# A change to a kernel

A Trainium2 kernel in raw Bass. Each change is traced through the code before it is run; then its result is given, and at the end why.

## The inputs

From the reference program:

~~~python
D_MODEL = 1024
BATCH = 1
SEQ = 512
DEPTH = 2
CHUNK = 64
Q_BLOCK = 128
RMS_EPS = 1e-6
ROPE_THETA = 500000.0
MLA_ROPE_THETA = 10000.0
MACARON_WEIGHT = 0.5
N_MOD = 9
D_FF = 2816
FOX_HEADS = 8
FOX_HD = 64
FOX_GATE_BIAS = 3.0
DSA_HEADS = 8
DSA_HD = 64
DSA_ROT = DSA_HD // 4
IDX_HEADS = 4
IDX_HD = 64
IDX_ROT = IDX_HD // 4
DSA_TOPK_MAX = 256
MLA_HEADS = 8
MLA_NOPE = 128
MLA_ROPE = 64
MLA_V = 128
MLA_Q_LORA = 384
MLA_KV_LORA = 256
MLA_DOWN = MLA_Q_LORA + MLA_KV_LORA + MLA_ROPE
HYB_SIZES = (FOX_HEADS * FOX_HD, FOX_HEADS * FOX_HD, FOX_HEADS * FOX_HD, FOX_HEADS,
             DSA_HEADS * DSA_HD, DSA_HEADS * DSA_HD, DSA_HEADS * DSA_HD,
             IDX_HEADS * IDX_HD, IDX_HEADS, IDX_HD)
HYB_IN = sum(HYB_SIZES)
HYB_OUT = FOX_HEADS * FOX_HD + DSA_HEADS * DSA_HD
N_EVEN = (DEPTH + 1) // 2
N_ODD = DEPTH // 2
D_FF_2 = 4 * D_MODEL
EPS = 1e-6
NEG_BIG = -1e30
M_HEADS = 4
M_DIM = D_MODEL // 16
M_WIDTH = M_HEADS * M_DIM
M_CONV = 4
M_CHUNK = 128
def setup_inputs(seed=0):
    out = dict(first_inputs(seed))
    for name, value in second_inputs(seed + 1).items():
        if name != "x":
            out[name + "_2"] = value
    return out
def setup_inputs(seed=0):
    import zlib
    import numpy as np
    out = dict(_drawn_inputs(seed))
    spreads = {}
    factors = {'norm_g': 5.083,
     'fox_b_f': 3.504,
     'mla_q_norm': 8.0,
     'mla_kv_norm': 8.0,
     'mlstm_norm_g_2': 8.0,
     'diff_q_norm_g_2': 7.515,
     'diff_k_norm_g_2': 7.57,
     'diff_subln_g_2': 4.37,
     'hgrn_lb_param_2': 3.283,
     'hgrn_norm_g_2': 8.0}
    for name, (base, spread) in spreads.items():
        noise = np.random.default_rng([zlib.crc32(name.encode()), seed]).standard_normal(out[name].shape)
        drawn = base * np.exp(spread * noise) if base else spread * noise
        out[name] = __import__('jax').numpy.asarray(drawn.astype(out[name].dtype))
    for name, factor in factors.items():
        out[name] = (out[name] * factor).astype(out[name].dtype)
    return out
~~~

## The kernel

This version passes the check below. Parts that the changes do not touch are left out, as marked.

~~~python
import math
from contextlib import ExitStack
import numpy as np
import concourse.bass as bass
from concourse import mybir
F32 = mybir.dt.float32
F32R = mybir.dt.float32r
I32 = mybir.dt.int32
U32 = mybir.dt.uint32
ALU = mybir.AluOpType
ACT = mybir.ActivationFunctionType
AX = mybir.AxisListType
P = 128
T = 512
NB = T // P
# ... lines 16 to 33 left out
DIFF_H = 4
# ... lines 35 to 52 left out
COFF2, NCONST2 = _offsets(CONSTS2)
# ... lines 54 to 65 left out
        for ch, per in chains:
# ... lines 67 to 77 left out
class Chain:
    def __init__(self, eng, sem):
        self.eng, self.sem, self.n = eng, sem, 0
        self.it, self.per, self.base = None, 0, 0
    def enter(self, per):
        self.base, self.per = self.n, per
# ... lines 84 to 87 left out
    def __call__(self, ins):
        self.n += 1
        ins.then_inc(self.sem, 1)
        self.eng.wait_ge(self.sem, self.n if self.it is None else self.it * self.per + self.n)
# ... lines 92 to 95 left out
        self.cut = 0
# ... lines 97 to 100 left out
        self.wo = False
        self.seen = {}
    def got(self, name, n=1):
        self.seen[name] = self.seen.get(name, 0) + n
        self.eng.wait_ge(self.sems(name), self.seen[name])
# ... lines 106 to 129 left out
XQ, XK, XO, AQ, AK, HQ, HF, HG, GI, GF, XV, AV, HV, SP = 0, 2, 4, 6, 10, 14, 16, 18, 20, 21, 22, 24, 28, 30
def build(nc, x, small, consts, consts2, pos, adab, w, out):
    with ExitStack() as ctx:
        sems = {}
        def s(name):
            if name not in sems:
                sems[name] = ctx.enter_context(nc.semaphore(name))
            return sems[name]
        place = {}
# ... lines 139 to 147 left out
        big = sb("big", [P, 32, T])
        wk = sb("wk", [P, 6, T])
        tabs = sb("tabs", [P, 4, T])
        ring = sb("ring", [P, RING, SLAB])
        S = sb("S", [P, 2, T])
        E = sb("E", [P, 4, T])
        ET = sb("ET", [P, 2, T])
        ada_in = sb("ada_in", [P, 2, DC * 256])
# ... lines 156 to 172 left out
        row_of = sb("row_of", [P, 8], F32R)
        u_lo = over("u_lo", [P, DC, T], "u")
        Z = nc.alloc_sbuf_tensor_at("Z", [P, 4, T], F32, offset=place["rt"])
# ... lines 176 to 181 left out
        big_r = over("big_r", [P, 32, T], "big")
# ... lines 183 to 185 left out
        cst2 = ada_in[:, :, :].rearrange("p a b -> p (a b)")
        gate_raw = cst2[:, NCONST2:NCONST2 + 64 * DEPTH].rearrange("p (l f c j) -> p l f c j", l=DEPTH, f=2, j=4)
        gate_flat = cst2[:, NCONST2:NCONST2 + 64 * DEPTH].rearrange("p (l i) -> p l i", l=DEPTH)
        gate_w = nc.alloc_sbuf_tensor_at("gate_w", [P, DEPTH, GATE_W], F32R, offset=place["ada_in"] + 4 * (NCONST2 + P))
        def gate_weights(l, c):
            return gate_w[:, l, 4 * c:4 * c + P]
        LP = [ctx.enter_context(nc.psum_tensor(f"LP{i}", [P, 2, T], F32)) for i in range(2)]
        XBS = ctx.enter_context(nc.psum_tensor("XB", [P, 4, T], F32))
# ... lines 194 to 201 stand in the diff
            return selw[:, 21 - i:21 - i + rows]
        def halves_of(i):
            return sel40[0:40, i * P:(i + 1) * P]
        def qk_rows(i, r=slice(0, 40)):
            return big[r, 26 + i, :]
        def qk_parts(i, r=slice(0, 40)):
# ... lines 208 to 214 stand in the diff
        def memory_step(n):
            return n % 2, n // 2
        def gate_row(i):
            return big[0:4, (GI, GF)[i], :] if i < 2 else tmp[0:4, (i - 2) // 2, T * (i % 2):T * (i % 2) + T]
        def gate_rest(i):
            return big[32 * i:32 * i + 4, 27 + i, :]
        RQ, RKV = tabs[:, 0, :], tabs[:, 1, :]
        def latent_root(i, b=0, n=NB):
            return st[:, 16 + 4 * i + b:16 + 4 * i + b + n]
        def latent_high(c):
            return big_r[:, KN + c, :] if c < CKV else kv_high[:, c - CKV, :]
        def latent_squares(c):
            return Z[:, c, :] if c < 4 else tmpf[:, 1024:1536]
        AD = tmp[:, :, :].rearrange("p a (b t) -> p (a b) t", t=T)
        OD = [tabs[:, 0:3, :].rearrange("p a b -> p (a b)").rearrange("p (j t) -> p j t", j=2),
              wk[:, 0:3, :].rearrange("p a b -> p (a b)").rearrange("p (j t) -> p j t", j=2)]
        def cc(name, a=0, n=None):
            t, (o, wd) = (cst, COFF[name]) if name in COFF else (cst2, COFF2[name])
            return t[:, o + a:o + (wd if n is None else a + n)]
        rt4 = st[:, 54:58]
        R = tabs[:, 3, :]
# ... lines 236 to 265 left out
        def blk(b):
            return slice(b * P, (b + 1) * P)
        def half(i):
            return slice(64 * (i % 2), 64 * (i % 2) + 64)
# ... lines 270 to 275 left out
        def ffn_order(up, down, ada, more=0):
# ... lines 277 to 292 left out
        for name, n, width, _, two in ORDER:
# ... lines 294 to 337 left out
        def first_ada(eng, a):
            if a < FIRST:
                eng.wait_ge(s(f"ada_first{a}"), 16)
            else:
                eng.wait_ge(s(f"ada_in{a % 2}"), 16)
# ... lines 343 to 345 left out
        def _(sp):
            pl = Place(sp, s)
            def load_ada(a, it):
# ... lines 349 to 354 left out
                sp.dma_start(ada_in[:, a % 2, :], src).then_inc(s(f"ada_in{a % 2}"), 16)
# ... lines 356 to 378 left out
            for name, n, width, _, _ in ORDER:
                n_ada = beside(pl, name)
                if name == consts2_at:
                    sp.wait_ge(s("ada_summed"), N_ADA)
                    sp.dma_start(cst2[:, 0:NCONST2], consts2).then_inc(s("const2_in"), 16)
# ... lines 384 to 408 left out
        def _(pe):
            pl = Place(pe, s)
            def mm(o, lhsT, rhs, start=True, stop=True):
                return pe.matmul(o, lhsT=lhsT, rhs=rhs, start=start, stop=stop)
# ... lines 413 to 496 left out
            def fill_heads(n, times):
                if times and pl.head + n // NB > 1:
                    pe.wait_ge(s("o_taken"), pl.head + n // NB - 1)
# ... lines 500 to 576 left out
            def diff_attention(l, score, val, beside):
                n_units = DIFF_H * NB
                u0, p0, h0 = 2 * l * n_units, pl.prob, pl.head
                for n in range(n_units + 3):
# ... lines 581 to 597 left out
                    if n >= 3:
                        i = n - 3
                        hh, qb = divmod(i, NB)
                        if qb == 0 and h0 + hh >= 2:
                            pe.wait_ge(s("o_taken"), h0 + hh - 1)
# ... lines 603 to 632 left out
            def index_products(first):
# ... lines 634 to 636 left out
                for n in range(first, first + 2):
# ... lines 638 to 640 left out
                    mm(idx_bank(n), big[half(i), IQ + i // 2, blk(qb)],
                       big[half(i), IK, 0:(qb + 1) * P]).then_inc(s("idx_done"), 1)
# ... lines 643 to 677 left out
            def duo_attention(pairs, scores, val, beside=None, wide=False):
                n_steps = pairs * NB
                for n in range(n_steps + 3):
# ... lines 681 to 696 left out
                    if n >= 3:
                        k, (g, qb) = pl.duo + n - 3, divmod(n - 3, NB)
                        if qb == 0 and wide:
                            pe.wait_ge(s("o_taken"), pl.head + 2 * g)
                        elif qb == 0 and pl.head + g >= 2:
                            pe.wait_ge(s("o_taken"), pl.head + g - 1)
# ... lines 703 to 728 left out
            pe.wait_ge(s("o_taken"), pl.head)
# ... lines 730 to 787 left out
            pe.wait_ge(s("o_taken"), pl.head)
# ... lines 789 to 792 left out
            for l in range(DEPTH):
# ... lines 794 to 899 left out
                def memory_scores(n):
                    cp, b = memory_step(n)
                    if n >= 2:
                        pe.wait_ge(s("ms_ready"), u0 + n - 1)
                    for j in range(2):
                        last = mm(LP[(n + 1) % 2][:, j, 0:T - b * P], big[half(j), XK + cp, blk(b)],
                                  big[half(j), XQ + cp, b * P:T])
                    last.then_inc(s("mqk_done"), 1)
# ... lines 908 to 911 left out
                def beside_maps(n):
# ... lines 913 to 925 left out
                    if n == 16:
                        pe.wait_ge(s("em_taken"), l + 1)
                        pl.got("conv_silu", 4)
                        memory_scores(0)
# ... lines 930 to 933 left out
                diff_attention(l, diff_score, lambda hh, b: av[:, b, blk(hh)], beside_maps)
                def weighted(n):
                    cp, b = memory_step(n)
                    pe.wait_ge(s("ms_ready"), u0 + n + 1)
                    sn = (S, ET)[n % 2]
                    for j in range(2):
                        hh = 2 * cp + j
                        mm(XB[cp][half(j), b * P:T], xv[:, b, 64 * hh:64 * hh + 64], sn[:, j, 0:T - b * P],
                           start=b == 0, stop=b == NB - 1)
                    for j in range(2):
                        rows = slice(32 * (2 * cp + j), 32 * (2 * cp + j) + 32)
                        last = mm(XB[2][rows, b * P:T], cc("ones", 0, 32), sn[:, j, 0:T - b * P],
                                  start=b == 0, stop=b == NB - 1)
# ... lines 947 to 986 stand in the diff
                    slot, p = slab % RING, group % 2
                    high, rest = w_high(pl.cut + k, DC * 256), w_lo[:, slot, :]
                    if chunks[0] == 2:
                        pe.wait_ge(s(f"lin_taken{p}"), group // 2)
                        if BESIDE[pl.cut + k]:
                            pe.wait_ge(s("wo_cut"), wo_cuts(pl.cut + k))
                        else:
                            pe.wait_ge(s("w_cut"), normal_cuts(pl.cut + k))
                    for c in chunks:
                        u_high, u_rest = src(c)
                        for f in range(2):
                            o, cols = LP[p][:, f, :], slice(c * 256 + f * P, c * 256 + f * P + P)
                            mm(o, high[:, cols], u_high, start=c == 2, stop=False)
                            mm(o, rest[:, cols], u_high, start=False, stop=False)
# ... lines 1001 to 1007 stand in the diff
                last.then_inc(s("den_cols"), 1)
                out_products(0, range(5, DC))
                pl.got("num_squared")
                for b in range(NB):
                    for cp in range(2):
# ... lines 1013 to 1018 stand in the diff
                    for b in range(NB):
                        for j in range(2):
                            last = mm(XB[2 + cp][half(j), blk(b)], mem_col(cp, j, b).to_broadcast([P, 64]), cc("ident"))
                last.then_inc(s("num_spread"), 1)
                out_products(1, range(6, DC))
                out_products(0, range(2))
                out_products(1, range(2))
                for k in (2, 3):
                    out_products(k, (2, 3, 4, 5, 6, 7, 0, 1))
                pl.cut += WIDTH[f"wo{l}"][0]
                pl.slab += WIDTH[f"wo{l}"][0]
                pl.group += WIDTH[f"wo{l}"][0]
                pl.wo = True
# ... lines 1032 to 1036 left out
        def _(act):
            pl = Place(act, s)
            def f(o, i, fn, **kw):
                return act.activation(o, i, fn, **kw)
            def high(q, it=0):
# ... lines 1042 to 1046 left out
                f(used_part(q, w_high(q, width)), used_part(q, ring[:, slot, 0:width]), ACT.Copy).then_inc(s("w_high"), 1)
            def high_quarter(q, i):
# ... lines 1049 to 1051 left out
                f(quarter(w_high(q, width), i), quarter(ring[:, slot, :], i), ACT.Copy).then_inc(s("wo_high"), 1)
            def high_mixed(name, c, n=1):
                o = mixed_high(name, c)
                if n == 1:
                    f(o, u[:, c, :], ACT.Copy).then_inc(s("mix_high"), 1)
                else:
                    f(big_r[:, AV + c:AV + c + n, :], u[:, c:c + n, :], ACT.Copy).then_inc(s("mix_high"), n)
# ... lines 1059 to 1078 left out
            def high_input(dst, shift=None):
                for c in range(DC):
                    act.wait_ge(s("u_scaled"), pl.tu + c + 1)
                    if shift is None:
                        f(dst[:, c, :], u[:, c, :], ACT.Copy).then_inc(s("u_high"), 1)
# ... lines 1084 to 1087 left out
            def late_chunk(c, gains, twice):
                f(u_hi2[:, c, :], h[:, c, :], ACT.Copy, scale=gains[:, c:c + 1]).then_inc(s("u_high"), 1)
                if c >= 3:
                    act.wait_ge(s("sq_added"), pl.seen.get("sq_added", 0) + c - 2)
                f(square_home(c, True), h[:, c, :], ACT.Square).then_inc(s("h_squared"), 1)
                if twice:
                    if c >= 3:
                        act.wait_ge(s("second_added"), c - 2)
                    f(square_home(c, True, True), h[:, c, :], ACT.Square, scale=sp_("final_g", c)).then_inc(s("seconds"), 1)
# ... lines 1097 to 1104 left out
            def late_rms(gains, per=1, cut_at=(7,), twice=False):
# ... lines 1106 to 1118 left out
                f(rt4, XB[1][:, 0:NB], ACT.Sqrt, scale=1.0 / D, bias=cc("eps")).then_inc(s("rt_ready"), 1)
                pl.norm += 1
                if twice:
                    pl.got("second_mean")
                    f(mean4, mean4, ACT.Sqrt, bias=cc("eps")).then_inc(s("second_root"), 1)
            def hrms(per=1, cut_at=(7,)):
# ... lines 1125 to 1143 left out
                f(rt4, XB[1][:, 0:NB], ACT.Sqrt, scale=1.0 / D, bias=cc("eps")).then_inc(s("rt_ready"), 1)
# ... lines 1145 to 1166 left out
            def angles(k):
                for i in range(4) if k == DC - 1 else ():
                    pl.got("ang_ready")
                    f(tabs[:, i, :], big[:, ANGLES[i], :], ACT.Sin).then_inc(s("tab_ready"), 1)
            def diff_attention(l, beside):
                n_units = DIFF_H * NB
                u0, p0 = 2 * l * n_units, pl.prob
                for n in range(n_units + 2):
# ... lines 1175 to 1183 left out
                    if n >= 2:
# ... lines 1185 to 1188 left out
                        f(ET[:, i % 2, 0:W], XB[3][:, 0:W], ACT.Copy).then_inc(s("pt_done"), 1)
                    beside(n)
                pl.prob += n_units
            def duo_attention(pairs, beside=None, behind=None):
                n_steps = pairs * NB
                for n in range(n_steps + 2):
                    if n >= 2:
# ... lines 1196 to 1200 left out
                        f(pt[:, :, 0:W], LP[1][:, :, 0:W], ACT.Copy).then_inc(s("duo_pt"), 1)
# ... lines 1202 to 1222 left out
            def index_relus(first):
                for n in range(first, first + 2):
                    act.wait_ge(s("idx_done"), n + 1)
                    f(idx_bank(n), idx_bank(n), ACT.Relu, scale=0.125).then_inc(s("idx_relu"), 1)
            def hyb_take(k):
                g, c = pl.group + k, 2 * HYB_ORDER[k]
                act.wait_ge(s("lin_done"), pl.slab + k + 1)
                if c == IK:
# ... lines 1231 to 1236 left out
                    f(big[64:128, IK, :], o[0:64, :], ACT.Copy).then_inc(s(f"lin_taken{g % 2}"), 1)
# ... lines 1238 to 1240 left out
            def gates_and_index(k, it):
# ... lines 1242 to 1246 left out
                if k == 2:
                    pl.got("gate_abs")
                    f(hyb_row(2), hyb_row(2), ACT.Exp, scale=-1.0).then_inc(s("scalar_chain"), 1)
                    pl.got("scalar_chain")
                    f(gate_logs, hyb_row(2), ACT.Ln, bias=1.0).then_inc(s("gate_ln"), 1)
            def take_gates(first, banks):
                for i, bank in enumerate(banks):
                    act.wait_ge(s("cum_spread"), first + i + 1)
                    f(cum_tile(first + i), bank[:, :], ACT.Copy).then_inc(s("cum_taken"), 1)
# ... lines 1256 to 1280 left out
            def latent_square(k, it):
# ... lines 1282 to 1286 left out
                f(o, LP[(first + k) % 2][:, 0:n, :], ACT.Square).then_inc(s("latent_squared"), 1)
            def round_latents(k):
                act.wait_ge(s(f"lin_taken{(first + k) % 2}"), (first + k) // 2 + 1)
                for c in ((0, 1), (2, 3), (4,))[k]:
                    f(latent_high(c), big[:, c, :], ACT.Copy).then_inc(s("latent_high"), 1)
# ... lines 1292 to 1314 left out
            for l in range(DEPTH):
# ... lines 1316 to 1320 left out
                def squares_of(k, it):
                    k += 1
                    if 1 <= k < 5:
                        act.wait_ge(s("lin_done"), pl.slab + k)
                        c = 22 + 2 * ((k - 1) % 2)
                        f(big[:, c:c + 2, :], LP[(first + k) % 2][:, :, :], ACT.Square).then_inc(s("qk_squared"), 1)
                        c = AQ + 2 * k - 2
                        gains = sp_("qn", l) if k < 3 else key_gain(l)
                        f(big[:, c:c + 2, :], LP[(first + k) % 2][:, :, :], ACT.Copy, scale=gains)\
                            .then_inc(s(f"lin_taken{(first + k) % 2}"), 1)
                    if k == 1:
                        f(gate_rest(0), XB[2][64:68, :], ACT.Copy)
                        f(gate_rest(1), XB[2][96:100, :], ACT.Copy).then_inc(s("gates_moved"), 1)
# ... lines 1334 to 1346 left out
                def behind_slab(k):
                    if k == 2:
                        qk_root(0)
                    if k == 4:
                        pl.got("gate_abs")
                        f(gate_row(4), gate_row(4), ACT.Exp, scale=-1.0).then_inc(s("scalar_chain"), 1)
                        pl.got("scalar_chain")
                        f(gate_row(4), gate_row(4), ACT.Ln, bias=1.0).then_inc(s("gate_ln"), 1)
                        qk_root(1)
                    if k == 5:
                        slab_taken(k)
                        f(big[:, SP:SP + 2, :], big[:, HF:HF + 2, :], ACT.Sigmoid, scale=-1.0).then_inc(s("scalar_chain"), 1)
# ... lines 1359 to 1367 left out
                    if k == 7:
                        pl.got("em_log")
                        f(gate_row(0), gate_row(0), ACT.Exp, scale=-1.0).then_inc(s("em_rows"), 1)
# ... lines 1371 to 1386 left out
                def square_head(g, home):
                    act.wait_ge(s("o_taken"), o0 + g + 1)
                    f(home, u[:, 2 + g, :], ACT.Square).then_inc(s("mix_squared"), 1)
                def memory_exp(n):
# ... lines 1391 to 1394 left out
                    for j in range(2):
                        hh = 2 * cp + j
                        f(E[:, 2 * (n % 2) + j, 0:T - b * P], Z[:, hh, b * P:T], ACT.Exp,
                          bias=tokw[:, 4 * b + hh:4 * b + hh + 1]).then_inc(s("me_done"), 1)
                def beside_maps(n):
                    if n == 9:
                        pl.got("h_mix")
                        f(tabs[:, 0:2, :], u[:, 6:8, :], ACT.Square).then_inc(s("mix_squared"), 1)
                        square_head(0, wk[:, 0, :])
                    if n in (10, 12):
                        pl.got("g_ready")
                        f(Z[:, n - 10:n - 8, :], LP[1][:, :, :], ACT.Copy).then_inc(s("g_taken"), 1)
                    if n == 13:
                        square_head(1, wk[:, 1, :])
                    if n == 16:
                        square_head(2, wk[:, 2, :])
                        act.wait_ge(s("probs_done"), pl.prob + DIFF_H * NB - 1)
                        memory_exp(0)
                diff_attention(l, beside_maps)
                act.wait_ge(s("probs_done"), pl.prob)
                memory_exp(1)
                square_head(3, tabs[:, 2, :])
                high_quarter(pl.cut, 0)
# ... lines 1418 to 1438 stand in the diff
                high(pl.cut + 3)
                pl.got("mix_ready")
                high_mixed(f"wo{l}", 0, 2)
                pl.slab += WIDTH[f"wo{l}"][0]
                pl.group += WIDTH[f"wo{l}"][0]
                pl.cut += WIDTH[f"wo{l}"][0]
                late_rms(sp_("norm2", l * DC, DC), 2, (4, 6))
                for part in "ab":
                    g0 = pl.group
                    pl.low += 8
                    def square(k, it):
                        p = (g0 + k) % 2
                        act.wait_ge(s(f"lin_taken{p}"), at((g0 + k) // 2 + 1, it, RING // 2))
                        f(tmp[:, p, :], tmp[:, p, :], ACT.Square).then_inc(s("silu_done"), 1)
                    layer(f"up{l}{part}", square)
                    layer(f"down{l}{part}", last=part == "b")
        @block.gpsimd
        def _(gp):
            pl = Place(gp, s)
            def rest(q, it=0):
                slab, width = CUT_SLABS[q]
                gp.wait_ge(s("w_high"), at(normal_cuts(q), it, RING))
                gp.tensor_tensor(used_part(q, w_lo[:, slab % RING, 0:width]), used_part(q, ring[:, slab % RING, 0:width]),
                                 used_part(q, w_high(q, width)).bitcast(F32), ALU.subtract).then_inc(s("w_cut"), 1)
# ... lines 1463 to 1561 left out
            def rope(k, it):
# ... lines 1563 to 1565 left out
                for c in HYB_TURN[k] if k < len(HYB_TURN) else ():
# ... lines 1567 to 1569 left out
                    gp.tensor_tensor(big[:, 22 + r % 2, :], big[:, c, :], tabs[:, 1, :], ALU.mult).then_inc(s("rope_cos"), 1)
# ... lines 1571 to 1626 left out
        def _(dve):
            pl = Place(dve, s)
            link = Chain(dve, s("vector_chain"))
            tt, ts, stt = dve.tensor_tensor, dve.tensor_scalar, dve.scalar_tensor_tensor
            def ada_acc_(a, it, amid=None, slot=0):
# ... lines 1632 to 1634 left out
                else:
                    dve.wait_ge(s(f"ada_in{a % 2}"), at(16 * (a // 2 - FIRST // 2 + 1), it, 16 * RING // 2))
# ... lines 1637 to 1665 left out
            def take(name, body, before=None):
                n = WIDTH[name][0]
                n_ada = beside(pl, name)
                def one(k, it):
# ... lines 1670 to 1688 left out
            def root_total():
                dve.wait_ge(s("rt_ready"), pl.norm + 1)
                pl.norm += 1
                dve.reciprocal(root4(0, NB), rt4).then_inc(s("rstd_ready"), 1)
            def quarter_rest(q, i):
                slab, width = CUT_SLABS[q]
                pl.got("wo_high")
                ins = tt(quarter(w_lo[:, slab % RING, :], i), quarter(ring[:, slab % RING, :], i),
                         quarter(w_high(q, width), i).bitcast(F32), ALU.subtract)
                if i == 3:
                    ins.then_inc(s("wo_cut"), 1)
            def rest_mixed(name, c):
                pl.got("mix_high")
                tt(u_lo[:, c, :], u[:, c, :], mixed_high(name, c).bitcast(F32), ALU.subtract).then_inc(s("mix_cut"), 1)
# ... lines 1703 to 1734 left out
            def late_input(gains, twice=False):
# ... lines 1736 to 1743 left out
                if twice:
                    link(dve.reciprocal(first4, rt4))
                    link(tt(mean4, first4, first4, ALU.mult))
                    stt(mean4, XB[1][:, NB:2 * NB], 1.0 / D, mean4, ALU.mult, ALU.mult).then_inc(s("second_mean"), 1)
# ... lines 1748 to 1750 left out
                else:
                    dve.reciprocal(root4(0, NB), rt4).then_inc(s("rstd_ready"), 1)
# ... lines 1753 to 1768 left out
            def cut_hidden(k, it, p, first, per, product):
# ... lines 1770 to 1774 left out
                ts(big_r[:, dyn(big, k, it, per, per), :], o, 1.0, None, ALU.mult).then_inc(s("h_high"), 1)
# ... lines 1776 to 1779 left out
            def position_table(i):
# ... lines 1781 to 1789 left out
                for freq, quarter in ((("invf16", 0), ("invf16", 1), ("invf64", 0), ("invf64", 1))[i],):
# ... lines 1791 to 1794 left out
                    link(ts(x2, x2, MAGIC, None, ALU.subtract))
                    link(stt(x1, x2, -C1, x1, ALU.mult, ALU.add))
                    link(stt(x1, x2, -C2, x1, ALU.mult, ALU.add))
                    link(stt(x1, x2, -C3, x1, ALU.mult, ALU.add))
                    link(ts(x1, x1, math.pi / 2 * quarter, -3.1415925, ALU.add, ALU.max))
                    ts(o, x1, 3.1415925, None, ALU.min).then_inc(s("ang_ready"), 1)
                    dve.wait_ge(s("ang_ready"), i + 1)
            def second_block_constants():
                dve.wait_ge(s("const2_in"), 16 * (1 + 2 * DEPTH))
# ... lines 1804 to 1809 stand in the diff
                link(ts(seld, cc("blk64", 0, 46), 0.0, None, ALU.mult))
                for r in (0, 32):
                    link(dve.tensor_copy(seld[:, 6 + r:8 + r], selw[:, 6:8]))
                link(ts(sel40[0:40, :], cc("causal")[0:40, :], 0.0, None, ALU.mult))
                for r in (0, 32):
                    link(dve.tensor_copy(sel40[r:r + 8, :].rearrange("p (i t) -> p i t", t=64),
                                         cc("ident", r, 8)[r:r + 8, :].unsqueeze(2).to_broadcast([8, 8, 64])))
                link(ts(gate_w[:, :, 0:64], gate_flat, 1.0, None, ALU.mult))
                link(tt(gate_w[:, :, 64:128], gate_flat, gate_w[:, :, 0:64].bitcast(F32), ALU.subtract))
# ... lines 1819 to 1824 left out
                for l in range(DEPTH):
                    ins = tt(st[:, 18 + 2 * l:20 + 2 * l], lb[:, 2 * l:2 * l + 2], st[:, 16:18], ALU.subtract)
# ... lines 1827 to 1829 left out
                link(dve.reciprocal(st[:, 28:30], st[:, 26:28]))
# ... lines 1831 to 1848 left out
            def ffn(l, j, up, down):
# ... lines 1850 to 1856 left out
                def add(k, it, p):
                    at_ = dyn(h, k, it, 1, 1)
                    o, g = h[:, at_, :], gate[:, at_]
                    stt(o, LP[p][:, 0:1, :], g, o, ALU.mult, ALU.add).then_inc(s(f"lin_taken{p}"), 1)
# ... lines 1861 to 1904 left out
            def diff_attention(l, dst, lam, beside):
                n_units = DIFF_H * NB
                u0, p0, h0 = 2 * l * n_units, pl.prob, pl.head
                def out_of(g):
                    dve.wait_ge(s("pv_done"), p0 + (g + 1) * NB)
                    dve.tensor_copy(u[:, dst + g, :], LP[0][:, (h0 + g) % 2, :]).then_inc(s("o_taken"), 1)
# ... lines 1911 to 1937 left out
            def duo_attention(pairs, bias, dst, beside=None, wide=False):
                n_steps = pairs * NB
                def out_of(g):
                    dve.wait_ge(s("pv_duo"), pl.duo + (g + 1) * NB)
                    for j in range(2) if wide else ():
                        dve.tensor_copy(u[:, dst + 2 * g + j, :], LP[0][:, j, :]).then_inc(s("o_taken"), 1)
                    if not wide:
                        dve.tensor_copy(u[:, dst + g, :], LP[0][:, (pl.head + g) % 2, :]).then_inc(s("o_taken"), 1)
                for n in range(n_steps + 3):
# ... lines 1947 to 1958 left out
                    if 1 <= n <= n_steps:
# ... lines 1960 to 1962 left out
                        link(dve.reciprocal(stat[:, e:e + 2, 3:4], stat[:, e:e + 2, 1:2]))
                        for j in range(2):
                            ts(E[:, e + j, 0:W], E[:, e + j, 0:W], stat[:, e + j, 3:4], None, ALU.mult)\
# ... lines 1966 to 1971 left out
                pl.head += 2 * pairs if wide else pairs
# ... lines 1973 to 1978 left out
            dve.wait_ge(s("bias_in"), 16)
            dve.wait_ge(s("ada_summed"), UP0)
            tt(mod[:, 0:2 * UP0], XB[3][:, 0:2 * UP0], modb[:, 0:2 * UP0], ALU.add).then_inc(s("ada_done"), UP0)
            ffn(0, 0, "gu00", "dn00")
            dve.wait_ge(s("const_in"), 32)
# ... lines 1984 to 1990 stand in the diff
                r40, g = slice(0, 40), pl.group + 1
                dve.wait_ge(s(f"lin_taken{g % 2}"), g // 2 + 1)
                link(ts(hyb_row(0), big[r40, GT, :], sp_("foxb")[r40, :], None, ALU.add))
                link(ts(hyb_row(1), hyb_row(0), 0.0, None, ALU.min))
                stt(hyb_row(2), hyb_row(0), -1.0, hyb_row(0), ALU.mult, ALU.max).then_inc(s("gate_abs"), 1)
            def gates_sum():
                pl.got("gate_ln")
                link(tt(gate_logs, hyb_row(1), gate_logs, ALU.subtract))
                link(dve.tensor_tensor_scan(hyb_row(1), ones_row(slice(0, 40)), gate_logs, 0.0, ALU.mult, ALU.add))
                low = slice(32, 40)
                link(ts(cum_parts[0:40, :], hyb_row(1), 1.0, None, ALU.mult))
                tt(cum_parts[low, :], sq[low, 1, :], cum_parts[low, :].bitcast(F32), ALU.subtract)\
                    .then_inc(s("cum_ready"), 1)
            def index_sums(first):
                for n in range(first, first + 2):
# ... lines 2006 to 2010 left out
                    stt(sc, idx_bank(n), iwc, before, ALU.mult, ALU.add).then_inc(s("idx_used"), 1)
# ... lines 2012 to 2097 left out
            def latent_recip(i):
                pl.got("latent_root")
                dve.reciprocal(latent_root(i), latent_root(i)).then_inc(s("latent_recip"), 1)
# ... lines 2101 to 2104 left out
            def scaled(dst0, tile):
                def body(k, it, p):
                    tt(big[:, dst0 + 2 * k:dst0 + 2 * k + 2, :], LP[p][:, :, :],
                       tile.unsqueeze(1).to_broadcast([P, 2, T]), ALU.mult).then_inc(s(f"lin_taken{p}"), 1)
# ... lines 2109 to 2125 left out
            def values_taken(k, it, p):
                tt(mv[k], LPF[p].rearrange("p (t c) -> p t c", c=256),
                   latent_root(1).unsqueeze(2).to_broadcast([P, NB, 256]), ALU.mult).then_inc(s(f"lin_taken{p}"), 1)
# ... lines 2129 to 2144 left out
            for l in range(DEPTH):
# ... lines 2146 to 2156 left out
                def gates_begin():
                    link(ts(gate_row(3), gate_row(1), sp_("gateb", 2 * l + 1)[r4, :], None, ALU.add))
                    link(ts(gate_row(2), gate_row(3), 0.0, None, ALU.min))
                    stt(gate_row(4), gate_row(3), -1.0, gate_row(3), ALU.mult, ALU.max).then_inc(s("gate_abs"), 1)
# ... lines 2161 to 2171 left out
                def turn_qk(k):
                    g = pl.group - 1 + k
                    dve.wait_ge(s(f"lin_taken{g % 2}"), g // 2 + 1)
                    for i in range(2):
# ... lines 2176 to 2180 left out
                        tt(big[:, c, :], sines, Z[:, r % 2, :], ALU.add).then_inc(s("rope_done"), 1)
# ... lines 2182 to 2216 left out
                def exponents(step):
# ... lines 2218 to 2222 left out
                    tt(X[:, :, 1, :], Bv[:, :, 1, :], ref, ALU.subtract).then_inc(s("x_ready"), 1)
# ... lines 2224 to 2318 left out
                def gate_diagonal(n):
# ... lines 2320 to 2323 left out
                    tt(g, g, cc("tri").unsqueeze(1).to_broadcast([P, 2, P]), ALU.add).then_inc(s("g_diag"), 1)
                def memory_weights(n):
# ... lines 2326 to 2328 left out
                    if n >= 2:
                        dve.wait_ge(s("m_out"), u0 + n - 1)
                    stt((S, ET)[n % 2][:, :, 0:W], LP[(n + 1) % 2][:, :, 0:W], 0.125, E[:, 2 * (n % 2):2 * (n % 2) + 2, 0:W],
# ... lines 2332 to 2341 left out
                        memory_weights(0)
                diff_attention(l, 2, st[:, 50 + l:51 + l], beside_maps)
                link(ts(st[:, 52:53], sp_("subln", l), 1.0 - init, None, ALU.mult))
                pl.got("h_g")
                pl.got("o_sigmoid")
# ... lines 2347 to 2374 stand in the diff
                link(tt(mem_cols, mem_cols, den, ALU.max))
                link(stt(mem_cols, mem_cols, RMS_EPS, mem_cols, ALU.mult, ALU.mult))
                pl.got("num_summed")
                stt(mem_cols, XB[3][:, 0:16], 1.0 / P, mem_cols, ALU.mult, ALU.add).then_inc(s("num_rows"), 1)
                pl.got("num_squared")
                link(stt(u[:, 0:2, :], XBS[:, 0:2, :], sp_("mnorm", l), big[:, XO:XO + 2, :], ALU.mult, ALU.mult))
                pl.got("num_root")
                dve.reciprocal(mem_cols, mem_cols).then_inc(s("num_recip"), 1)
                pl.got("num_spread")
                tt(u[:, 0:2, :], u[:, 0:2, :], XBS[:, 2:4, :], ALU.mult).then_inc(s("mix_ready"), 1)
                pl.got("mix_high", 2)
                tt(u_lo[:, 0:2, :], u[:, 0:2, :], big_r[:, AV:AV + 2, :].bitcast(F32), ALU.subtract)\
# ... lines 2387 to 2390 left out
                take(f"wo{l}", add2, lambda k: squares_before(k, True))
                pl.wo = True
                late_input(sp_("norm2", l * DC, DC))
                def square(k, it, p):
# ... lines 2395 to 2397 left out
                    stt(o, LP[p][:, :, :], 0.0, over_two(R), ALU.max, ALU.mult).then_inc(s(f"lin_taken{p}"), 1)
                    dve.wait_ge(s("silu_done"), at(pl.silu + k + 1, it, RING))
                    ts(big_r[:, dyn(big, k, it, 2, 2), :], o, 1.0, None, ALU.mult).then_inc(s("h_high"), 1)
# ... lines 2401 to 2409 left out
def _const_table(lam):
# ... lines 2411 to 2421 left out
    for name, half in (("rot16", 8), ("rot64", 32)):
# ... lines 2423 to 2438 left out
        same = i[:, None] // (2 * b) == i[None, :] // (2 * b)
        lv.append((same & (i[:, None] // b % 2 == 0) & (i[None, :] // b % 2 == 1)) * 1.0)
    put("levels", np.concatenate(lv, 1))
    for name, rot, theta in (("invf16", 16, 500000.0), ("invf64", 64, 10000.0)):
        half = rot // 2
        f = np.exp(np.float32(-math.log(theta) * 2.0) * np.arange(half, dtype=np.float32) / np.float32(rot))
        col = np.zeros((64, 1), np.float32)
# ... lines 2446 to 2449 left out
    half = 8
# ... lines 2451 to 2459 left out
    for cp in range(2):
        for half in range(2):
# ... lines 2462 to 2477 left out
    def put(name, v, at=0, rows=P):
# ... lines 2479 to 2527 left out
        for i, part in enumerate("ab"):
# ... lines 2529 to 2549 left out
    got = r.results[0]["out"]
    return np.ascontiguousarray(got.transpose(1, 0, 2).reshape(D, T).T)[None]
~~~

## The check

Each version is built for the chip and then run in the instruction-level simulator with its race detector on. The run must end, and the outputs must be finite and agree with the reference within bounds. A version can fail by a data race, a semaphore race, a deadlock, NaN or inf, wrong values, a read of memory that it has not written, or a refusal by the build. The simulator fills memory that was never written with NaN and refuses most reads of bytes that still belong to an earlier tile. The race detector takes semaphore waits and drains, with what follows from them, as order. Queue order serves between TensorE's matmuls and transposes, except in the row-tile case below; on another engine it does not order a compute instruction's write after an earlier compute instruction's read, whatever the distance. It also counts as data races, when nothing orders them, two engines on one PSUM bank and 32-partition quadrant, reads included; two matmuls from different row tiles of one tiling mode into one bank and quadrant; and two Pool instructions in which different Q7 cores both read or both write the same 16 partitions, the cores being counted from each operand's start partition. A wait on an engine's compute instruction covers its earlier compute instructions. Most reads of SBUF or PSUM bytes last written under another tensor's name are refused, padding included.

## Change 1, to the kernel above

~~~diff
--- before.py
+++ after.py
@@ -194,8 +194,14 @@
         XB = [XBS[:, i, :] for i in range(4)]
         LPF = [t[:, :, :].rearrange("p a b -> p (a b)") for t in LP]
         sel40 = nc.alloc_sbuf_tensor_at("sel40", [P, T], F32R, offset=place["ada_in"] + 4 * (NCONST2 + T))
+        pair_of = nc.alloc_sbuf_tensor_at("pair_of", [P, 2, P], F32R, offset=place["ada_in"] + 4 * (NCONST2 + 2 * T + 120))
         selw = cst2[:, NCONST2 + 2 * T:NCONST2 + 2 * T + 32]
         seld = cst2[:, NCONST2 + 2 * T + 32:NCONST2 + 2 * T + 78]
+        selh = cst2[:, NCONST2 + 2 * T + 78:NCONST2 + 2 * T + 114]
+        def strip(b):
+            return slice(32 * b, 32 * b + 32)
+        def head_sums(i):
+            return selh[:, 3 - i:35 - i] if i < DIFF_H else half_sums(i - 2, 32)
         def half_sums(i, rows):
             return seld[:, 6 - 2 * i:6 - 2 * i + rows]
         def full_sums(i, rows):
@@ -208,7 +214,11 @@
             return big_r[r, 29 - i, :]
         def mix_col(i, b=None, n=1):
             return ada_acc[:, 0:32] if b is None else ada_acc[:, 8 * b + i:8 * b + i + n]
+        mix_roots, mix_whole = big[:, GI, 0:P], big[:, GI, P:2 * P]
+        mix_parts = big_r[:, GF, 0:P], big_r[:, GF, P:2 * P]
         em_cols, mem_cols = ada_acc[:, 32:48], ada_acc[:, 48:64]
+        def mix_bank(i):
+            return LP[0][:, 0, :] if i == 5 else XB[3][:, :]
         def mem_col(cp, j, b):
             o = 4 * b + 2 * cp + j
             return mem_cols[:, o:o + 1]
@@ -947,40 +957,40 @@
                     last.then_inc(s("m_out"), 1)
                 def mix_sum(i, square):
                     for b in range(NB):
-                        o = 8 * b + i
-                        if i < DIFF_H:
-                            last = mm(XB[3][:, o:o + 1], square[:, blk(b)], cc("ones", 0, 1))
-                        else:
-                            last = mm(XB[3][:, o:o + 2], square[:, blk(b)], selw[:, 6:8])
+                        last = mm(XB[3][strip(b), 0:P], head_sums(i), square[:, blk(b)], start=i == 4, stop=i == 3)
                     return last
                 def mix_spread(i):
                     if i == 0:
                         pl.got("mix_recip")
-                    else:
+                    elif i < 5:
                         pe.wait_ge(s("mix_scaled"), 6 * l + i)
-                    for b in range(NB):
-                        if i < DIFF_H:
-                            last = mm(XB[3][:, blk(b)], mix_col(i, b).to_broadcast([P, P]), cc("ident"))
-                        for j in range(2) if i >= DIFF_H else ():
-                            last = mm(XB[3][half(j), blk(b)], mix_col(2 * i - 4 + j, b).to_broadcast([P, 64]), cc("ident"))
+                    for part in mix_parts:
+                        for b in range(NB):
+                            if i < DIFF_H:
+                                one = row_of[strip(b), i:i + 1].to_broadcast([32, P])
+                            else:
+                                one = pair_of[strip(b), i - DIFF_H, :]
+                            last = mm(mix_bank(i)[:, blk(b)], one, part[strip(b), :], start=part is mix_parts[0],
+                                      stop=part is mix_parts[1])
                     last.then_inc(s("mix_spread"), 1)
+                weighted(0)
+                pe.wait_ge(s("o_taken"), pl.head)
+                memory_scores(1)
                 pl.got("mix_squared", 4)
                 for cp in range(2):
-                    mix_sum(4 + 2 * cp, tabs[:, cp, :])
+                    mix_sum(4 + cp, tabs[:, cp, :])
                 for hh in range(3):
                     mix_sum(hh, wk[:, hh, :])
-                pe.wait_ge(s("o_taken"), pl.head)
-                memory_scores(1)
-                weighted(0)
+                memory_scores(2)
+                weighted(1)
                 pl.got("mix_squared")
                 mix_sum(3, tabs[:, 2, :]).then_inc(s("mix_summed"), 1)
-                for n in range(2, 2 * NB + 1):
+                for n in range(3, 2 * NB + 1):
                     if n < 2 * NB:
                         memory_scores(n)
                     weighted(n - 1)
-                    if n >= 4:
-                        mix_spread(n - 4)
-                mix_spread(5)
+                    if n >= 5:
+                        mix_spread(n - 5)
                 src = mixed(f"wo{l}")
                 def out_products(k, chunks):
                     slab, group = pl.slab + k, pl.group + k
@@ -1001,7 +1011,10 @@
                             last = mm(o, high[:, cols], u_rest, start=False, stop=c == 1)
                     if chunks[-1] == 1:
                         last.then_inc(s("lin_done"), 1)
-                out_products(0, range(2, 5))
+                out_products(0, range(2, 4))
+                mix_spread(4)
+                mix_spread(5)
+                out_products(0, range(4, 5))
                 pl.got("den_copied")
                 for b in range(NB):
                     last = pe.transpose(XB[2][:, blk(b)], E[:, 0, blk(b)], cc("ident"))
@@ -1013,6 +1026,7 @@
                         o = 4 * b + 2 * cp
                         last = mm(XB[3][:, o:o + 2], Z[:, cp, blk(b)], selw[:, 6:8])
                 last.then_inc(s("num_summed"), 1)
+                pe.wait_ge(s("mix_scaled"), 6 * (l + 1))
                 out_products(1, range(2, 6))
                 pl.got("num_recip")
                 for cp in range(2):
@@ -1418,21 +1432,22 @@
                 for n in range(2, 2 * NB):
                     memory_exp(n)
                     high_quarter(pl.cut + (n - 1) // 4, (n - 1) % 4)
-                    if n == 2:
+                    if n == 3:
                         pl.got("mix_summed")
-                        f(mix_col(0), XB[3][:, 0:32], ACT.Sqrt, scale=1.0 / P, bias=cc("eps")).then_inc(s("mix_root"), 1)
-                    if n >= 5:
-                        act.wait_ge(s("mix_scaled"), 6 * l + n - 4)
-                        high_mixed(f"wo{l}", n - 3)
+                        f(mix_roots, XB[3][:, 0:P], ACT.Sqrt, scale=1.0 / P, bias=cc("eps")).then_inc(s("mix_root"), 1)
+                    if n >= 6:
+                        act.wait_ge(s("mix_scaled"), 6 * l + n - 5)
+                        high_mixed(f"wo{l}", n - 4)
                 high_quarter(pl.cut + 1, 3)
-                act.wait_ge(s("mix_scaled"), 6 * l + 4)
-                high_mixed(f"wo{l}", 5)
+                for c in (4, 5):
+                    act.wait_ge(s("mix_scaled"), 6 * l + c - 1)
+                    high_mixed(f"wo{l}", c)
+                act.wait_ge(s("m_out"), (l + 1) * 2 * NB)
+                f(E[:, 0, :], XB[2][:, :], ACT.Copy).then_inc(s("den_copied"), 1)
+                f(Z[:, 0:2, :], XBS[:, 0:2, :], ACT.Square).then_inc(s("num_squared"), 1)
                 for i in (4, 5):
                     pl.got("h_gated")
                     high_mixed(f"wo{l}", 2 + i)
-                act.wait_ge(s("m_out"), (l + 1) * 2 * NB)
-                f(E[:, 0, :], XB[2][:, :], ACT.Copy).then_inc(s("den_copied"), 1)
-                f(Z[:, 0:2, :], XBS[:, 0:2, :], ACT.Square).then_inc(s("num_squared"), 1)
                 high(pl.cut + 2)
                 pl.got("num_rows")
                 f(mem_cols, mem_cols, ACT.Sqrt).then_inc(s("num_root"), 1)
@@ -1804,6 +1819,12 @@
                 tt(gain[:, :], sp_("final_g", 0, DC), sp_("norm1", 0, DC), ALU.mult).then_inc(s("gain_ready"), 1)
                 link(ts(cc("causal"), cc("causal"), -1.0, None, ALU.mult))
                 link(ts(selw, cc("blk64", 0, 32), 0.0, None, ALU.mult))
+                link(ts(selh, cc("blk64", 0, 36), 0.0, None, ALU.mult))
+                link(dve.tensor_copy(selh[:, 3:4], cc("ones", 0, 1)))
+                for i in range(2):
+                    for j in range(2):
+                        col = row_of[:, 4 + 2 * i + j:5 + 2 * i + j].bitcast(F32)
+                        link(dve.tensor_copy(pair_of[:, i, 64 * j:64 * j + 64], col.to_broadcast([P, 64])))
                 link(ts(selw[:, 6:7], cc("blk64", 0, 1), 2.0, None, ALU.mult))
                 link(ts(selw[:, 7:8], cc("blk64", 64, 1), 2.0, None, ALU.mult))
                 link(dve.tensor_copy(selw[:, 21:22], cc("ones", 0, 1)))
@@ -1984,7 +2005,7 @@
             pl.got("tab_ready", 4)
             link(dve.tensor_reduce(turn_sign, cc("rot16"), AX.X, ALU.add))
             link(ts(tabs[:, 0, :], tabs[:, 0, :], turn_sign, -1.0, ALU.mult, ALU.mult))
-            for r in (0, 32):
+            for r in (0, 32, 64, 96):
                 link(dve.tensor_copy(row_of[r:r + 32, :], cc("ident", r, 8)[r:r + 32, :]))
             mod_in(0, 1)
             def gates_high():
@@ -2347,28 +2368,37 @@
                 def mix_scale(i):
                     pl.got("mix_spread")
                     gains = st[:, 52:53] if i < DIFF_H else sp_("hnorm", l)
-                    stt(u[:, 2 + i, :], u[:, 2 + i, :], gains, XB[3][:, :], ALU.mult, ALU.mult)\
+                    stt(u[:, 2 + i, :], u[:, 2 + i, :], gains, mix_bank(i), ALU.mult, ALU.mult)\
                         .then_inc(s("mix_scaled"), 1)
                     if i >= DIFF_H:
                         dve.wait_ge(s("mix_scaled"), 6 * l + i + 1)
                         cp = i - DIFF_H
                         tt(u[:, 6 + cp, :], u[:, 6 + cp, :], big[:, HG + cp, :], ALU.mult).then_inc(s("h_gated"), 1)
+                def mix_factors():
+                    pl.got("mix_root")
+                    link(dve.reciprocal(mix_whole, mix_roots))
+                    link(ts(mix_parts[0], mix_whole, 1.0, None, ALU.mult))
+                    tt(mix_parts[1], mix_whole, mix_parts[0].bitcast(F32), ALU.subtract).then_inc(s("mix_recip"), 1)
                 for n in range(1, 2 * NB + 1):
                     if n < 2 * NB - 1:
                         gate_diagonal(n + 1)
                     if n < 2 * NB:
                         memory_weights(n)
-                    quarter_rest(pl.cut + (n - 1) // 4, (n - 1) % 4)
-                    if n == 3:
-                        pl.got("mix_root")
-                        dve.reciprocal(mix_col(0), mix_col(0)).then_inc(s("mix_recip"), 1)
-                    if n >= 4:
-                        mix_scale(n - 4)
-                    if n >= 6:
-                        rest_mixed(f"wo{l}", n - 4)
-                mix_scale(5)
+                    if n <= 4:
+                        quarter_rest(pl.cut, n - 1)
+                    if n == 4:
+                        mix_factors()
+                    if n >= 5:
+                        mix_scale(n - 5)
+                    if n >= 7:
+                        rest_mixed(f"wo{l}", n - 5)
+                rest_mixed(f"wo{l}", 4)
+                for i in (4, 5):
+                    mix_scale(i)
                 for c in (5, 6, 7):
                     rest_mixed(f"wo{l}", c)
+                for i in range(4):
+                    quarter_rest(pl.cut + 1, i)
                 dve.wait_ge(s("den_cols"), l + 1)
                 den = XB[2][:, 0:T:32]
                 link(stt(mem_cols, den, -1.0, em_cols, ALU.mult, ALU.max))
~~~

### Trace

1. Hunks in order.
 - Set-up: new `pair_of` (F32R, in `ada_in`), `selh`, `strip`, `head_sums`.
 - Names: `mix_roots`/`mix_whole` in `big[:, GI]`, `mix_parts` in `big_r[:, GF]`, `mix_bank`.
 - PE: `mix_sum` packs the sums into four 32-partition strips of XB[3], columns 0:128. `mix_spread` uses K=32 strips and two parts. The order of `weighted`, `memory_scores` and the sums shifts by one.
 - PE tail: spreads 4 and 5 move between output products, with a new wait on `mix_scaled`.
 - ACT: one square root of XB[3][:, 0:P], rounding one trip later, `den_copied` earlier.
 - DVE constants: `selh` and `pair_of` are filled, and `row_of` gains rows 64 and 96.
 - DVE main: `mix_factors`, `mix_scale` from n=5, second slab's `quarter_rest` after the loop.

2. Are the new constants right? `selh` is 36 columns of zero with column 3 set to one. `selh[:, 3 - i:35 - i]` puts that one at output row i, for i=0..3. For i=4, `half_sums(2, 32)` is `seld[:, 2:34]`, whose columns 6 and 7 become rows 4 and 5. For i=5, `seld[:, 0:32]` gives rows 6 and 7. The copies at 38 and 39 fall outside both slices. `seld` holds 2.0 in each half, so 1/P makes a mean over 64. Rows 8 to 31 are zero sums and become sqrt(eps), which is finite.

3. `pair_of` reads `row_of` columns 4+2i+j, written by the loop over (0, 32, 64, 96). Row 32b+4+2i+j of `pair_of[:, i]` is one over columns 64j to 64j+63. That matches the sum rows. It occupies columns +120 to +376 past `NCONST2 + 2T`, beyond `selh` at +114. Whether this fits the 4096 columns of `ada_in` depends on `NCONST2`, whose value is left out. No overlap shows among the printed offsets.

4. Does `mix_sum` accumulate correctly? The issue order is i=4, 5, 0, 1, 2, then 3. `start=i == 4` clears the bits of bank XB[3] in one 32-partition quadrant per strip, because M=32. The Trainium skill's PSUM page makes the zero region the bank times the quadrants written, so four strips are independent. All have K=128, so there is one row position. Later sums add. This is sound.

5. Storage for the roots: GI=20 and GF=21 are the old gate rows, and HG+cp is 18 and 19, so the gate operand is not touched. ACT writes `mix_roots` after `pl.got("mix_summed")`. DVE writes `mix_whole` and then the first part through `link`, and last the second part, which raises `mix_recip`. PE reads `mix_parts` after `pl.got("mix_recip")`, under `big_r`, the name that wrote them. That closes names and order.

6. Now `mix_spread(0)`, by hand. `for part in mix_parts:` then `for b in range(NB):`. With part 0 the stationary operand is `row_of[strip(b), 0:1].to_broadcast([32, P])`, so K=32 and M=128, and the moving operand is `part[strip(b), :]`, N=128. The outputs:
 - b=0: operands on partitions 0:32, row tile 0, XB[3] columns 0:128, all partitions.
 - b=1: partitions 32:64, row tile 32, XB[3] columns 128:256.
 - b=2: row tile 64, columns 256:384.
 - b=3: row tile 96, columns 384:512.
 All four write the one bank XB[3] in all four quadrants.

7. Does anything order these four matmuls? Between the trips of b there is no `wait_ge`; the only waits stand before the loops, and `last.then_inc(s("mix_spread"), 1)` comes after all eight. The row position follows the start partition of the operands. The PSUM page of the Trainium skill says that different row tiles may not access one bank at the same time and that software must synchronise them. The check excepts row tiles from TensorE queue order. Disjoint columns do not help, since a bank times a quadrant is the unit. The pairs are b=0 with b=1, and so on, on every schedule.

8. Did the old form have this? The removed lines used `mix_col(i, b).to_broadcast([P, P])` with `cc("ident")`, K=128, a single row tile. The kept `memory_scores` does use `half(j)` rows, but writes `LP[...][:, j, ...]`, a different bank for each j. So the hazard is new in this change.

9. Are the written bits also wrong? `start=part is mix_parts[0]` is true for all four b in part 0. The start at b=1 clears the bits of the entire bank in all quadrants, including columns 0:128 just written. After b=3 only columns 384:512 have bits set. Part 1, with start False, then overwrites columns 0:384 with the residue alone and adds only in 384:512. Blocks 0 to 2 would be scaled by a rounding residue instead of the reciprocal root. This is a second, certain fault, of value.

10. `mix_bank(5)` is LP[0] bank 0. The partial `out_products(0, range(2, 4))` accumulates in `LP[p]` with p from `group % 2`. The widths that fix `pl.group` are left out. The added `pe.wait_ge(s("mix_scaled"), 6 * (l + 1))` before slab 1 is consistent with slab 0 in LP[1]. The last DVE read of LP[0], in `memory_weights(7)`, is covered by the `ms_ready` wait in `weighted(7)`.

11. Can the new order deadlock? DVE does `mix_factors` at n=4, after `memory_weights(4)`. ACT's root at n=3 needs `mix_summed`, which PE raises after `weighted(1)`, needing `ms_ready` u0+2, raised at DVE n=1. PE at n=5 runs `weighted(4)` and then spread 0; DVE n=5 does `memory_weights(5)`, whose scores PE has already issued, before `mix_scale(0)`. The second slab's `wo_cut` comes after `mix_scale(5)`, which needs only spreads 4 and 5, and those precede `out_products(1)`. No cycle shows.

12. Weighing: steps 7 and 9 are both certain. The row-tile conflict arises while the matmuls run, in the first `mix_spread(0)` of layer 0 of this block. The forecast is therefore a data race on PSUM bank XB[3] between row tiles, with wrong values behind it.

Verdict before the run: it fails with a data race (chance of passing: 4 in 100).

### Result

The version failed with a data race.

~~~text
PsumBankConflict: PSUM bank conflict (core 0): PE WRITE(XB) and the earlier PE WRITE(XB) both use PSUM bank 7, partitions 0-31, and nothing orders them: the earlier instruction is PE instruction #10147 and engine PE is only synchronized with PE instructions through #10136. PSUM collision: two Tensor Engine matmuls from different row tiles (stationary operands at SBUF partitions 0 and 32, tiling mode 32x128) write the same PSUM bank quadrant (partitions 0-127 and 0-127) without ordering. The PE array runs different row tiles of one tiling mode concurrently; on trn2 this is NRT error 1004 (PSUM_COLLISION) at 4 or more fp32 columns per matmul and silently wrong sums at 1-2 columns.
Prior Instruction I-10761 :  PE Matmult wait:S[mix_recip]>=1 out=[dt.float32@XB_set+1536:[[2048, 128], [1, 128]]] in=[dt.float32r@big_r_85_set+10752:[[16384, 32], [1, 128]], dt.float32r@row_of_76_set:[[8, 32], [0, 128]]] start_tensor_calc=True stop_tensor_calc=False tile_size=(32, 128) tile_position=(0, 0) 
Current Instruction I-10762 :  PE Matmult out=[dt.float32@XB_set+1664:[[2048, 128], [1, 128]]] in=[dt.float32r@big_r_85_set+535040:[[16384, 32], [1, 128]], dt.float32r@row_of_76_set+256:[[8, 32], [0, 128]]] start_tensor_calc=True stop_tensor_calc=False tile_size=(32, 128) tile_position=(32, 0) 
~~~

## Trying a fix

Step 7 of the trace found it: I-10761 and I-10762 are the b=0 and b=1 matmuls of `mix_spread(0)`, row tiles 0 and 32, in PSUM bank 7. A repair must order each strip after the last; putting b outermost also cures step 9's bit clearing.

~~~diff
--- before.py
+++ after.py
@@ -965,13 +965,14 @@
                     elif i < 5:
                         pe.wait_ge(s("mix_scaled"), 6 * l + i)
-                    for part in mix_parts:
-                        for b in range(NB):
-                            if i < DIFF_H:
-                                one = row_of[strip(b), i:i + 1].to_broadcast([32, P])
-                            else:
-                                one = pair_of[strip(b), i - DIFF_H, :]
-                            last = mm(mix_bank(i)[:, blk(b)], one, part[strip(b), :], start=part is mix_parts[0],
-                                      stop=part is mix_parts[1])
-                    last.then_inc(s("mix_spread"), 1)
+                    for b in range(NB):
+                        if b or i == 5:
+                            pe.wait_ge(s("mix_spread"), NB * (6 * l + i) + b)
+                        if i < DIFF_H:
+                            one = row_of[strip(b), i:i + 1].to_broadcast([32, P])
+                        else:
+                            one = pair_of[strip(b), i - DIFF_H, :]
+                        mm(mix_bank(i)[:, blk(b)], one, mix_parts[0][strip(b), :], start=True, stop=False)
+                        mm(mix_bank(i)[:, blk(b)], one, mix_parts[1][strip(b), :], start=False,
+                           stop=True).then_inc(s("mix_spread"), 1)
                 weighted(0)
                 pe.wait_ge(s("o_taken"), pl.head)
@@ -2367,5 +2368,5 @@
                 pl.got("o_sigmoid")
                 def mix_scale(i):
-                    pl.got("mix_spread")
+                    pl.got("mix_spread", NB)
                     gains = st[:, 52:53] if i < DIFF_H else sp_("hnorm", l)
                     stt(u[:, 2 + i, :], u[:, 2 + i, :], gains, mix_bank(i), ALU.mult, ALU.mult)\
~~~

Each strip's two matmuls share a row tile, and the next strip waits for their increment. A start then clears only bits of finished columns. `mix_spread` now rises four times per spread, 24 per layer, and DVE waits for four; spread 5 also waits for spread 4. The waits need only earlier PE work, so no cycle arises. The main risks are a fault hidden behind this one in the reordered tail, the reuse of GI and GF, and LP[0] under left-out lines. Chance of passing: 75 in 100.

The patched version passed the check.

The check passes, so the added waits order the row tiles and the values agree; the patched version was not run on a chip. It cures the fault. "A repair must order each strip after the last" is too strong: one contraction over all 128 partitions, as in the removed lines, would need no such waits. Spread 5's first wait spans different banks, and no run tested that wait or the new loop order alone.

## Why change 1 failed

The rule that decides the case is on the PSUM page of the Trainium skill: different row tiles may not access one bank and quadrant at the same time, and software must synchronise them. Before the change each of these matmuls contracted over all 128 partitions, so a single row tile served them all and queue order was enough.

A chip would be harmed: that page records error 1004 at 4 or more fp32 columns per matmul, and these have 128. This kernel on a chip is not run.

The trace in hindsight. The forecast was right. Steps 6 and 7 decided it and hold. Step 9's second fault follows from the zero-region rule, but the failing run stopped at the race, so it was not seen. The patched version lacks it: b is now the outer loop, so each block finishes its pair before the next start clears the bank's bits. Steps 3 and 10 rest on left-out widths, and step 11 partly on left-out lines. The failing run settles none of them; the patched version leaves those parts as they were, with more waits inside the spreads, and its pass shows no fault there.

To carry over. When a change cuts a matmul's contraction into strips of fewer partitions, list each strip's row tile and output bank: strips in different row tiles of one tiling mode that write one bank and quadrant need an order between them that queue order does not give, such as a semaphore wait, even at disjoint columns. Also check that no later start in that bank and quadrant clears the bits of a sum still open.
